# A change to a kernel

A Trainium2 kernel in raw Bass for eight cores. Each change is traced through the code before it is run; then its result is given, and at the end why.

## The inputs

From the reference program:

~~~python
D_MODEL = 1024
BATCH = 1
SEQ = 1024
DEPTH = 1
CHUNK = 64
PLE_DIM = 256
EPS = 1e-6
A_HEADS = 8
A_HEAD_DIM = 64
A_WIDTH = A_HEADS * A_HEAD_DIM
A_LOOKBACK = 8
A_BAND = A_LOOKBACK + 1
REL_CLIP = 128
N_REL = 2 * REL_CLIP + 1
B_HEADS = 4
B_KEY_DIM = 128
B_VAL_DIM = 128
B_QK_WIDTH = B_HEADS * B_KEY_DIM
B_V_WIDTH = B_HEADS * B_VAL_DIM
CONV_WIDTH = 4
B_CONV_CH = 2 * B_QK_WIDTH + B_V_WIDTH
D_FF = ((8 * D_MODEL // 3 + 255) // 256) * 256
N_BRANCH = 2
SPLIT_A = 3 * A_WIDTH
SPLIT_CONV = SPLIT_A + B_CONV_CH
SPLIT_Z = SPLIT_CONV + B_V_WIDTH
SPLIT_BETA = SPLIT_Z + B_HEADS
SPLIT_DECAY = SPLIT_BETA + B_HEADS
D_IN = SPLIT_DECAY + N_BRANCH * D_MODEL
kernel_name = "hybrid_chunked_attn_gated_deltanet_block"
_drawn_inputs = setup_inputs
def setup_inputs(seed: int = 0) -> dict:
    key = jax.random.key(seed)
    ks = jax.random.split(key, 24)
    f32 = jnp.float32
    def nrm(k, shape, scale):
        return jax.random.normal(k, shape, f32) * scale
    def gain(k, shape):
        return 1.0 + 0.1 * jax.random.normal(k, shape, f32)
    x = jax.random.normal(ks[0], (BATCH, SEQ, D_MODEL), f32)
    p = jax.random.normal(ks[1], (DEPTH, BATCH, SEQ, PLE_DIM), f32)
    g_mix = gain(ks[2], (DEPTH, D_MODEL))
    w_in = nrm(ks[3], (DEPTH, D_MODEL, D_IN), D_MODEL ** -0.5)
    conv_w = nrm(ks[4], (DEPTH, CONV_WIDTH, B_CONV_CH), CONV_WIDTH ** -0.5)
    a_log = jnp.log(jax.random.uniform(ks[5], (DEPTH, B_HEADS), f32, 1.0, 16.0))
    dt = jnp.exp(jax.random.uniform(ks[6], (DEPTH, B_HEADS), f32,
                                    np.log(1e-3), np.log(1e-1)))
    dt_bias = dt + jnp.log(-jnp.expm1(-dt))
    rel_bias = nrm(ks[7], (DEPTH, A_HEADS, N_REL), 0.1)
    w_onorm = gain(ks[8], (DEPTH, B_VAL_DIM))
    w_branch_a = nrm(ks[9], (DEPTH, A_WIDTH, D_MODEL), A_WIDTH ** -0.5)
    w_branch_b = nrm(ks[10], (DEPTH, B_V_WIDTH, D_MODEL), B_V_WIDTH ** -0.5)
    w_out = nrm(ks[11], (DEPTH, D_MODEL, D_MODEL), D_MODEL ** -0.5)
    g_ffn = gain(ks[12], (DEPTH, D_MODEL))
    w_gate_up = nrm(ks[13], (DEPTH, D_MODEL, 2 * D_FF), D_MODEL ** -0.5)
    w_down = nrm(ks[14], (DEPTH, D_FF, D_MODEL), D_FF ** -0.5)
    g_ple = gain(ks[15], (DEPTH, D_MODEL))
    w_ple_gate = nrm(ks[16], (DEPTH, D_MODEL, D_MODEL), D_MODEL ** -0.5)
    w_ple_proj = nrm(ks[17], (DEPTH, PLE_DIM, D_MODEL), PLE_DIM ** -0.5)
    g_final = gain(ks[18], (D_MODEL,))
    return {"x": x, "p": p, "g_mix": g_mix, "w_in": w_in, "conv_w": conv_w,
            "a_log": a_log, "dt_bias": dt_bias, "rel_bias": rel_bias, "w_onorm": w_onorm,
            "w_branch_a": w_branch_a, "w_branch_b": w_branch_b, "w_out": w_out,
            "g_ffn": g_ffn, "w_gate_up": w_gate_up, "w_down": w_down,
            "g_ple": g_ple, "w_ple_gate": w_ple_gate, "w_ple_proj": w_ple_proj,
            "g_final": g_final}
def setup_inputs(seed=0):
    import zlib
    import numpy as np
    out = dict(_drawn_inputs(seed))
    spreads = {}
    factors = {'rel_bias': 8.0, 'g_ple': 3.601}
    for name, (base, spread) in spreads.items():
        noise = np.random.default_rng([zlib.crc32(name.encode()), seed]).standard_normal(out[name].shape)
        drawn = base * np.exp(spread * noise) if base else spread * noise
        out[name] = __import__('jax').numpy.asarray(drawn.astype(out[name].dtype))
    for name, factor in factors.items():
        out[name] = (out[name] * factor).astype(out[name].dtype)
    return out
~~~

## The kernel

This version passes the check below. Parts that the changes do not touch are left out, as marked.

~~~python
import numpy as np
import concourse.bass as bass
from concourse import mybir
from contextlib import ExitStack
CORES, P, D = 8, 128, 1024
S = 1024
KT = D // P
HALF = KT // 2
TILES = S // P
OWN = S - P
A_HEADS, A_DIM, LOOKBACK, REL_CLIP, CHUNK = 8, 64, 8, 128, 64
PAIRS = A_HEADS // 2
# ... lines 13 to 18 stand in the diff
Q_COLS = P + 4
SUB = 32
ROUNDS = TILES // 2
# ... lines 22 to 27 left out
C_IDENT, C_ONES, C_CUM, C_MASK, C_ONORM, C_FOLD = 0, P, 2 * P, 3 * P, 4 * P, 5 * P
# ... lines 29 to 35 left out
THIRDS = ((0, OLD), (OLD, OLD + HALFW), (OLD + HALFW, S))
class Job:
    def __init__(self, kind, pieces, tokens=None, feature=None):
        self.kind, self.pieces, self.tokens, self.feature = kind, pieces, tokens, feature
        self.width = BANK if tokens is None else tokens[1] - tokens[0]
OWN_ORDER = (("conv_q", 0), ("key", 0), ("conv_q", 1), ("key", 1), ("query", 0), ("conv_q", 2), ("key", 2), ("query", 1),
             ("conv_q", 3), ("key", 3), ("query", 2), ("query", 3))
def early_jobs():
    jobs, n = [], 0
    def held(kind, feature, spans):
        nonlocal n
        for span in spans:
            jobs.append(Job(kind, [(n, k, k) for k in range(KT)], span, feature))
        n += 1
    for f in range(B_HEADS, FEATS):
# ... lines 51 to 58 stand in the diff
        else:
            held(kind, f, THIRDS[1:] if kind == "key" else ((OWN, S),))
# ... lines 61 to 64 left out
JOBS, N_EARLY = early_jobs()
Z_JOB = next(j for j, job in enumerate(JOBS) if job.kind == "z")
FIRST_MID = JOBS[Z_JOB].pieces[0][0]
def late_jobs(first):
    jobs, order, n = {}, [], first
# ... lines 70 to 75 left out
        for part in range(2):
# ... lines 77 to 93 left out
LATE, LATE_ORDER, N_BLOCKS = late_jobs(N_EARLY)
FIRST_LATE = LATE[("out", 0)].pieces[0][0]
# ... lines 96 to 102 stand in the diff
_last_use = {job_of(name).pieces[i][0]: (name, i) for name, i in _order}
for _name, _i in _order:
# ... lines 105 to 110 left out
        BLOCK_MARK[_b] = _count
    if _ends_job:
        JOB_MARK[_name] = _count
EARLY_RAW, WIDE_RAW, EARLY_W, MID_W, LATE_W = 2, 1 + TILES, 3, 4, 5
OLD_W = EARLY_W + MID_W + LATE_W
FIRST_OLD = 2 * B_HEADS
def raw_slot(n):
    return n % EARLY_RAW if n < N_WIDE else (n - N_WIDE + EARLY_RAW) % (EARLY_RAW + WIDE_RAW)
def w_slot(n):
# ... lines 120 to 126 stand in the diff
    turn = (n - FIRST_LATE) % (EARLY_W + LATE_W)
    if turn < LATE_W:
        return EARLY_W + MID_W + turn
    return (w_slot(FIRST_LATE - EARLY_W) + turn - LATE_W) % EARLY_W
# ... lines 131 to 133 left out
def weights_before(n):
    last = before(w_slot, n)[0]
# ... lines 136 to 140 left out
    if last is None and n >= FIRST_MID:
        return max(job.pieces[-1][0] for job in JOBS if job.kind in ("key", "value"))
# ... lines 143 to 148 stand in the diff
        n += 1
    return n
FIRST_JOBS = 3
ATTENTION_SLOTS = A_HEADS + 2
# ... lines 153 to 159 stand in the diff
    gates = [(j, i) for j in range(Z_JOB + 1, len(JOBS)) for i in range(KT)]
    steps += [gates[n:n + HALF] for n in range(0, 2 * KT, HALF)]
    gates = gates[2 * KT:]
# ... lines 163 to 166 left out
PIECES = steps_of_pieces()
ATTENTION0 = len(PIECES) - ATTENTION_SLOTS
ENDED = [[j for j, i in pieces if i == KT - 1] for pieces in PIECES]
_begun = [max((JOBS[j].pieces[i][0] for j, i in pieces), default=0) for pieces in PIECES]
BEGUN = [max(_begun[:n + 1]) for n in range(len(PIECES))]
CONV_JOBS = [j for j, job in enumerate(JOBS) if job.kind == "conv"]
# ... lines 173 to 190 stand in the diff
    def put(step, name, n=0):
        at.setdefault(step, []).append((name, n))
    put(1, "cols")
# ... lines 194 to 199 stand in the diff
    put(2, "silu", B_HEADS)
# ... lines 201 to 206 stand in the diff
        put(step + 3, "diag", h)
# ... lines 208 to 215 stand in the diff
        for k in range(begun, begun + count):
            put(step, "solve", k)
        begun += count
# ... lines 219 to 234 stand in the diff
        if t:
            put(c0 + 3 * t, "ks", t)
        put(c0 + 3 * t + 1, "tr", t)
        put(c0 + 3 * t + 2, "ds", t)
    last = c0 + 3 * (TILES - 1)
# ... lines 240 to 242 left out
    for n, step in enumerate((c0 + 10, c0 + 16, last + 2, last + 2)):
        put(step, "bias", n)
# ... lines 245 to 251 stand in the diff
               if what == name and (n < step or at < place))
WIDE_STEP = ATTENTION0 - 7
WEIGHTS_BY = []
for _step in range(len(PIECES)):
# ... lines 256 to 261 stand in the diff
    def freed(n):
        if n < N_WIDE:
# ... lines 264 to 266 left out
    first = N_WIDE + WIDE_RAW
    return sorted(range(EARLY_RAW, first), key=lambda n: (freed(n), n)) + list(range(first, N_BLOCKS))
RAW_ORDER = raw_order()
def hybrid_block(nc, x_t, x_own, p_t, blocks, consts_d, params_d, gains_d, bias_d, out_d, gc_rows):
    f32, f32r = mybir.dt.float32, mybir.dt.float32r
    ALU, ACT, AX = mybir.AluOpType, mybir.ActivationFunctionType, mybir.AxisListType
    ctx = ExitStack()
    with ctx:
        BASE, K = 16512, 1024
        PAD = CONV - 1
        def at(name, shape, dt, offset):
            return nc.alloc_sbuf_tensor_at(name, shape, dt, offset=BASE + int(offset) + (64 if offset >= 104 * K else 0))
        h_old = [at(f"h_old{n}", [P, KT, OLD], f32r, 12 * K * n) for n in range(2)]
        h_new = at("h_new", [P, 2, KT, WINDOW], f32r, 24 * K)
# ... lines 281 to 286 left out
        first_ones = at("first_ones", [P, P], f32, 152 * K)
        gc_t = at("gc_t", [MATS, P], f32, 153 * K)
# ... lines 289 to 295 stand in the diff
        qa = at("qa", [P, PAIRS, P], f32, 18 * K)
        qb = at("qb", [P, B_HEADS, P], f32, 20 * K)
        gcb = [at(f"gcb{n}", [P, TILES, P], f32, (114 + 4 * n) * K) for n in range(2)]
        dec7 = at("dec7", [P, B_HEADS, P], f32, 122 * K)
        squared = at("squared", [P, TILES, P], f32, 124 * K)
# ... lines 301 to 307 stand in the diff
        TTc = at("TTc", [P, MATS, SUB], f32, 203 * K)
        ROUND = 2 * B_HEADS
# ... lines 310 to 352 left out
        rstd_tok, neg_own = tiny("rstd_tok", 40), tiny("neg_own", 8)
# ... lines 354 to 370 left out
        def w_columns(n, a, part):
            w = w_part(n, a)
            return w[:, part, :] if EARLY_W <= w_slot(n) < EARLY_W + MID_W else w[:, part * BANK:(part + 1) * BANK]
# ... lines 374 to 376 left out
        ident = consts[:, C_IDENT:C_IDENT + P]
# ... lines 378 to 384 left out
        pair_a = ctx.enter_context(nc.psum_tensor("pair_a", [P, 2 * BANK], f32))
        one2 = ctx.enter_context(nc.psum_tensor("one2", [P, 2 * BANK], f32))
# ... lines 387 to 393 stand in the diff
            return bank.rearrange("p (m i) -> p m i", i=n)
        tok_ps, kk_ps = by_head(one2[:, :]), by_head(pair_b[:, :])
        turn_ps, state_ps = by_head(one[0]), by_head(one[1])
# ... lines 397 to 403 stand in the diff
            return [sem(n) for n in names.split()]
        params_loaded, consts_loaded, own_loaded, p_loaded, out_stored = sems(
            "params_loaded consts_loaded own_loaded p_loaded out_stored")
        x_loaded = [sem(f"x_loaded{k}") for k in range(KT)]
# ... lines 408 to 411 left out
        hi_made, lo_made, multiplied, emptied_dve, emptied_act = sems(
            "hi_made lo_made multiplied emptied_dve emptied_act")
        h_hi_made, h_lo_made, sq_act, sq_added, sum_ready, rstd_made, rows_made, cols_ready, cols_read = sems(
            "h_hi_made h_lo_made sq_act sq_added sum_ready rstd_made rows_made cols_ready cols_read")
        wg_zeroed, wg_hi, wg_made, g8_ready = sems("wg_zeroed wg_hi wg_made g8_ready")
# ... lines 417 to 432 stand in the diff
            "x_made x_sq xg_made hT_ready hT_hi hT_lo rstdx_made")
        sil_made, hid_made, hidT_ready, hidT_hi, hidT_lo, p_hi, p_lo, sig_made, out_act, out_dve, merge_read, gate_made, z_made = sems(
            "sil_made hid_made hidT_ready hidT_hi hidT_lo p_hi p_lo sig_made out_act out_dve merge_read gate_made z_made")
        def lo_wait(eng, n):
            eng.wait_ge(lo_made, n + 1)
# ... lines 438 to 444 stand in the diff
            nc.vector.tensor_tensor(w_part(n, 1), raw_block(n), w_part(n, 0).bitcast(f32), ALU.subtract).then_inc(lo_made, 1)
        class Ahead:
# ... lines 447 to 452 left out
        def bank_of(j):
            return banks[bank_number(j)]
        def job_done(eng, name):
            eng.wait_ge(multiplied, JOB_MARK[name])
        def emptied(eng, j):
            eng.wait_ge(emptied_act if EMPTIED_BY_ACT[j] else emptied_dve, EMPTIED[j])
# ... lines 459 to 462 left out
        def tile_of(t):
            return slice(t * P, (t + 1) * P)
        def window(tokens):
            return slice(tokens[0] - OLD, tokens[1] - OLD)
        def half_of(c):
            return slice(c * BANK, (c + 1) * BANK)
        def col(a, t, h):
            return a[:, t * B_HEADS + h:t * B_HEADS + h + 1]
        def cols(a, t):
            return a[:, t * B_HEADS:(t + 1) * B_HEADS].unsqueeze(2).to_broadcast([P, B_HEADS, P])
        def of_head(a, h):
            return a[:, :].rearrange("p (t h) -> p h t", h=B_HEADS)[:, h, :]
        def mats(r):
            return slice(ROUND * r, ROUND * (r + 1))
        def quarter(n):
            return slice(SUB * n, SUB * (n + 1))
        def tap(f, w):
            return params[:, P_CONV + CONV * f + w:P_CONV + CONV * f + w + 1]
        def moved(buf, s):
            return buf[:, PAD - s:PAD - s + S].rearrange("p (t i) -> p t i", i=P)
# ... lines 483 to 512 left out
        def _(pool):
# ... lines 514 to 517 left out
            for step in range(ATTENTION0):
                for name, n in STAGES[step]:
# ... lines 520 to 524 left out
                    if name == "kk":
                        pool.wait_ge(gcb_loaded[n % 2], 16 * (n // 2 + 1))
                        g.tensor_tensor(gcb[n % 2][:, :, :], gcb[n % 2][:, :, :],
                                        decay_mask.unsqueeze(1).to_broadcast([P, TILES, P]), ALU.add).then_inc(dtmp_made, 1)
                    if name == "diag":
                        pool.wait_ge(aT_made, n + 1)
# ... lines 531 to 537 stand in the diff
                            pool.wait_ge(tt_made, 1)
                            for T in T64:
# ... lines 540 to 552 left out
        def _(act):
# ... lines 554 to 585 left out
            A(rstd[:, :], rstd[:, :], ACT.Exp, scale=-0.5).then_inc(rstd_made, 1)
            def silu(f):
                act.wait_ge(conv_made, CONV_FEATURES.index(f) + 1)
                table("silu_and_others")
                dst = kvb[:, :, f, :] if f < FEATS else qb[:, f - FEATS, :]
                A(dst, dst, ACT.Silu).then_inc(silu_made, 1)
            def empty(j):
# ... lines 593 to 602 stand in the diff
                    A(z_unit[:, :], bank_of(j), ACT.Exp, scale=neg_own[:, 0:1]).then_inc(emptied_act, 1)
                else:
                    A(gate_sb[:, half_of(c - 1)], bank_of(j), ACT.Copy, scale=rstd_tok[:, 32:33]
                      ).then_inc(emptied_act, 1)
            def ended_before(step):
                if step:
# ... lines 609 to 618 stand in the diff
                    if name == "decay":
                        log_exp()
# ... lines 621 to 627 left out
                    if name == "cum":
                        log_exp()
                        act.wait_ge(gc_ready, 1)
                        A(gc_sb[:, :], one[1][:, 0:MATS], ACT.Copy).then_inc(gc_read, 1)
                        A(neg_gc[:, :], one[1][:, 0:MATS], ACT.Copy, scale=-1.0)
                        A(gam[:, :], one[1][:, 0:MATS], ACT.Exp).then_inc(gc_read, 1)
                        A(g_end[:, :], one[1][:, MATS:2 * MATS], ACT.Exp).then_inc(gc_read, 1)
                    if name == "gc":
                        act.wait_ge(gct_ready, 1)
                        A(gc_t[:, :], pair_b[0:MATS, 0:P], ACT.Copy).then_inc(gct_made, 1)
                        act.wait_ge(gct_made, 1)
                        act.dma_start(gc_rows, gc_t[:, :]).then_inc(gc_stored, 16)
                        log_exp()
                        act.wait_ge(gdiff_made, 1)
# ... lines 642 to 651 stand in the diff
                        A(of_head(rinv, n), of_head(ln_ss, n), ACT.Exp, scale=0.5).then_inc(r_made, 1)
                    if name == "prep":
                        log_exp()
                        act.wait_ge(dtmp_made, n + 1)
                        act.wait_ge(cb_made, n + 1)
                        own = TILES - 1
                        A(dec7[:, n, :], gcb[n % 2][:, own, :], ACT.Exp, bias=col(neg_gc, own, n))
# ... lines 659 to 664 stand in the diff
                        A(Ns32[quarter(3), :, :], n32_ps[1][quarter(3), :, :], ACT.Copy, scale=-1.0).then_inc(ns32_made, 1)
                    if name == "u32":
# ... lines 667 to 671 left out
                    if name == "n64":
                        act.wait_ge(n64_ready, n + 1)
                        A(Ns64[UPPER, :, :], n64_ps[UPPER, :, :], ACT.Copy, scale=-1.0).then_inc(ns64_made, 1)
# ... lines 675 to 688 stand in the diff
                            last = A(kvb[:, n, h, :], turn_ps[:, h, :], ACT.Copy, scale=col(rinv, n, h))
                        last.then_inc(vtok_made, 1)
# ... lines 691 to 708 left out
                    if name == "bias":
                        act.wait_ge(tr_ready, (3, 5, TILES, TILES)[n])
                        if n == A_HEADS // 2 - 1:
                            act.wait_ge(ds_ready, TILES - 1)
                        two = slice(2 * n, 2 * n + 2)
                        act.dma_start(bias[:, two, :], bias_d[:, two, :]).then_inc(bias_loaded[n], 16)
                    if name == "osum":
# ... lines 716 to 720 left out
                        A(ro[:, :], ln_o[:, :], ACT.Exp, scale=-0.5).then_inc(o_inv_made, 1)
                ahead.to(weights_by(step))
# ... lines 723 to 729 stand in the diff
                if u < A_HEADS:
                    act.wait_ge(max_made, u + 1)
                    if u >= 2:
                        act.wait_ge(prT_ready, u - 1)
                    A(pr[u % 2][:, :], sc[u % 2][:, :], ACT.Exp, bias=nmax[:, u % 2:u % 2 + 1],
                      accum_out=row_sum[:, u % 4:u % 4 + 1]).then_inc(pr_made, 1)
                if u == A_HEADS - 1:
                    act.wait_ge(yT_ready, 1)
                    A(yT[1][0][:, :, :], by_head(pair_a[:, half_of(1)]), ACT.Copy).then_inc(yT_hi, 1)
                if 1 <= u <= A_HEADS:
                    act.wait_ge(prT_ready, u)
                    if u >= 3:
                        act.wait_ge(oa_ready, u - 2)
# ... lines 743 to 833 left out
        def _(dve):
            V = nc.vector
            TTs, STT, TS = V.tensor_tensor, V.scalar_tensor_tensor, V.tensor_scalar
# ... lines 837 to 860 left out
                    add_squares(k - 3)
            ahead.to(EARLY_W - 1)
# ... lines 863 to 872 stand in the diff
                dve.drain()
                last = TS(dst, src[:, Q_COLS - P:], tap(f, CONV - 1), None, ALU.mult)
# ... lines 875 to 878 left out
            def empty(j):
                job, f = JOBS[j], JOBS[j].feature
                job_done(dve, j)
                src, norm = bank_of(j)[:, :job.width], rstd[:, job.tokens[0]:job.tokens[1]]
                if job.kind == "conv":
                    buf = convin[f % 2]
                    TTs(buf[:, PAD + job.tokens[0]:PAD + job.tokens[1]], src, norm, ALU.mult).then_inc(emptied_dve, 1)
                elif job.kind == "key":
                    TTs(ka[:, f, window(job.tokens)], src, norm, ALU.mult).then_inc(emptied_dve, 1)
                else:
                    more = bank_of(j)[:, job.width:2 * job.width]
                    if job.kind == "conv_q":
                        f -= FEATS
                        dst = cq[:, :]
                    else:
                        dst = qa[:, f, :]
                    V.tensor_copy(dst, more)
                    dve.drain()
                    TTs(dst, src, dst, ALU.add).then_inc(emptied_dve, 1)
                    dve.drain()
                    last = TTs(dst, dst, norm, ALU.mult)
                    if job.kind == "conv_q":
                        taps_of_query(qb[:, f, :], dst, FEATS + f).then_inc(conv_made, 1)
# ... lines 902 to 921 left out
            for step in range(ATTENTION0):
                if step < RECURSION0:
                    ahead.to(weights_by(step - 1))
                for name, n in STAGES[step]:
# ... lines 926 to 938 left out
                    if name == "taps":
                        taps(convin[n % 2], n).then_inc(conv_made, 1)
                    if name == "rates":
# ... lines 942 to 948 left out
                        STT(g4, g4, -1.0, per_head, ALU.mult, ALU.mult).then_inc(g_made, 1)
                    if name == "ends":
                        dve.wait_ge(gc_read, 3)
                        TTs(gdiff[:, :], one[1][:, MATS:2 * MATS], gc_sb[:, :], ALU.subtract).then_inc(gdiff_made, 1)
# ... lines 953 to 964 stand in the diff
                    if name == "prep":
                        dve.wait_ge(dec_made, n + 1)
                        dve.wait_ge(kk_ready, n + 1)
# ... lines 968 to 986 stand in the diff
                        V.transpose(Tc[:, :, :].rearrange("p m j -> p j m"), Y[:, :, :].rearrange("p i j -> p j i")
                                    ).then_inc(inv_made, 1)
                    if name == "ks":
                        dve.wait_ge(ks_ready, n)
                        dve.wait_ge(vtok_made, n + 1)
# ... lines 992 to 1135 left out
        def _(pe):
            mm, tr = nc.tensor.matmul, nc.tensor.transpose
            PASSES = ((0, 0), (0, 1), (1, 0))
            def marked(last, name, i):
                if (name, i) in MARKED:
                    last.then_inc(multiplied, 1)
            FIRST_LO = PASSES[1:]
            def piece(j, i, passes=PASSES):
                job = JOBS[j]
                n, part, k = job.pieces[i]
                first, end = i == 0, i == len(job.pieces) - 1
                if first or job.pieces[i - 1][0] != n:
# ... lines 1148 to 1156 stand in the diff
                    both = bank_of(j)[:, :2 * job.width].rearrange("p (a n) -> p a n", a=2)
                    if not first:
# ... lines 1159 to 1168 left out
            def gates(k, a):
                first, end = k + a == 0, k == KT - 1 and a == 1
# ... lines 1171 to 1198 left out
            def key(t):
                return lambda h: kvb[:, t, B_HEADS + h, :]
            last_query = max(j for j, job in enumerate(JOBS) if job.kind == "query")
# ... lines 1202 to 1208 stand in the diff
                rows = slice(A_DIM * (h % 2), A_DIM * (h % 2 + 1))
                for a, e in ((0, BANK), (BANK, WINDOW)):
                    last = mm(pair_a[:, a:e], qa[rows, h // 2, :], ka[rows, h // 2, a:e], start=True, stop=True)
                last.then_inc(sc_ready, 1)
            for step in range(ATTENTION0):
                for place, (name, n) in enumerate(STAGES[step]):
# ... lines 1215 to 1229 left out
                    if name == "tok":
# ... lines 1231 to 1239 left out
                        last.then_inc(tok_ready, 1)
                    if name == "kk":
                        if n:
                            pe.wait_ge(aT_made, n)
# ... lines 1244 to 1248 left out
                        last.then_inc(kk_ready, 1)
                    if name == "n32":
                        pe.wait_ge(inv_made, 1)
# ... lines 1252 to 1258 stand in the diff
                                last = mm(n32_ps[half][b, m, :], aT_all[a, ROUND * n + m, b], Tc[a, ROUND * n + m, :],
                                          start=True, stop=True)
# ... lines 1261 to 1272 left out
                    if name == "n64":
# ... lines 1274 to 1277 left out
                        else:
                            pe.wait_ge(aT_made, B_HEADS)
# ... lines 1280 to 1283 left out
                    if name == "u64":
                        pe.wait_ge(ns64_made, n + 1)
                        if n:
                            pe.wait_ge(tt_final, n)
                        for m in range(ROUND):
# ... lines 1289 to 1313 stand in the diff
                    if name == "tr":
                        pe.wait_ge(tt_final, n // 2 + 1)
                        if n:
                            pe.wait_ge(R_made, n)
# ... lines 1318 to 1323 stand in the diff
                        if n < TILES - 1:
                            heads(state_ps, lambda h: kdec_all[:, h, n, :], lambda h: w_[:, h, :], ds_ready)
# ... lines 1326 to 1328 left out
                    if name == "kq":
                        pe.wait_ge(silu_made, len(CONV_FEATURES))
# ... lines 1331 to 1343 left out
            def stream(name, x, out, start=0, end=None, begins=True, ends=True):
                pieces = LATE[name].pieces
                for i in range(len(pieces))[start:end]:
                    n, part, k = pieces[i]
# ... lines 1348 to 1460 left out
def held(w):
    k, n = w.shape[0] // P, w.shape[1] // P
    return w.reshape(k, P, n, P).transpose(2, 1, 0, 3).reshape(n, P, k * P)
def streamed(w):
    k, n = w.shape[0] // (2 * P), w.shape[1] // BANK
    return w.reshape(k, 2, P, n, BANK).transpose(3, 0, 2, 1, 4).reshape(n, k, P, 2 * BANK)
def kernel(**inputs):
    import concourse.bacc as bacc
    from concourse.bass_utils import run_bass_kernel_spmd
    a = {k: np.asarray(v) for k, v in inputs.items()}
# ... lines 1471 to 1477 stand in the diff
    o += 4 * qkv
    w_gates8 = w_in[:, o:o + 8].reshape(KT, P, 8).transpose(1, 0, 2).reshape(P, 8 * KT)
    gates = streamed(w_in[:, o + 8:o + 8 + 2 * D])
# ... lines 1481 to 1487 stand in the diff
        parts += [down[name[2], name[1]] if name[0] == "down" else late[name[0]][name[1], start // 2:end // 2]]
    blocks = np.concatenate([x.reshape(-1, P, 2 * BANK) for x in parts]).astype(f, copy=False)
# ... lines 1490 to 1494 left out
    taps = a["conv_w"][0].reshape(CONV, 3, B_HEADS, P)[:, [2, 1, 0]].reshape(CONV, 12, P)
# ... lines 1496 to 1509 left out
    for c in range(CORES):
        own = slice(c * P, (c + 1) * P)
        tokens = np.zeros((S, D), f)
# ... lines 1513 to 1520 left out
    aps = [nc.dram_tensor(n, v.shape, mybir.dt.float32, kind="ExternalInput").ap() for n, v in maps[0].items()]
    aps.append(nc.dram_tensor("out", (P, D), mybir.dt.float32, kind="ExternalOutput").ap())
    aps.append(nc.dram_tensor("gc_rows", (TILES * B_HEADS, P), mybir.dt.float32, kind="Internal").ap())
# ... lines 1524 to 1526 left out
~~~

## The check

Each version is built for the chip and then run in the instruction-level simulator with its race detector on. The run must end, and the outputs must be finite and agree with the reference within bounds. A version can fail by a data race, a semaphore race, a deadlock, NaN or inf, wrong values, a read of memory that it has not written, or a refusal by the build. The simulator fills memory that was never written with NaN and refuses most reads of bytes that still belong to an earlier tile.

## Change 1, to the kernel above

~~~diff
--- before.py
+++ after.py
@@ -13,6 +13,7 @@
 WINDOW = 5 * P
 OLD = S - WINDOW
 HALFW = WINDOW // 2
+VALUE_TILES = WINDOW // P
 BANK = 512
 B_HEADS, B_DIM, CONV = 4, 128, 4
 FEATS = 2 * B_HEADS
@@ -51,8 +52,9 @@
         held("conv", f, THIRDS)
     for f in range(B_HEADS):
         held("conv", f, THIRDS)
-    for f in range(PAIRS):
-        held("value", f, THIRDS[1:])
+    for t in range(VALUE_TILES):
+        jobs.append(Job("value", [(n + k // 2, k % 2, k) for k in range(KT)], None, t))
+    n += KT // 2
     for kind, f in OWN_ORDER:
         if kind == "conv_q":
             held(kind, FEATS + f, ((S - Q_COLS, S),))
@@ -96,7 +98,10 @@
 N_WIDE = FIRST_MID
 JOB_MARK, BLOCK_MARK, MARKED = {}, {}, set()
 _count = 0
-_order = [(j, i) for j in range(len(JOBS)) for i in range(KT)]
+VALUE_JOBS = [j for j, job in enumerate(JOBS) if job.kind == "value"]
+_order = [(j, i) for j in range(VALUE_JOBS[0]) for i in range(KT)]
+_order += [(j, i) for i in range(KT) for j in VALUE_JOBS]
+_order += [(j, i) for j in range(VALUE_JOBS[-1] + 1, len(JOBS)) for i in range(KT)]
 _order += [(name, i) for name, start, end in LATE_ORDER for i in range(start, end)]
 def job_of(name):
     return LATE[name] if isinstance(name, tuple) else JOBS[name]
@@ -120,7 +125,7 @@
     if n < FIRST_OLD:
         return n % EARLY_W
     if n < FIRST_MID:
-        return (2, 0, 1, OLD_W)[(n - FIRST_OLD) % (EARLY_W + 1)]
+        return (2, 0, OLD_W, 1)[(n - FIRST_OLD) % (EARLY_W + 1)]
     if n < FIRST_LATE:
         turn = (n - FIRST_MID) % (MID_W + EARLY_W)
         return EARLY_W + turn if turn < MID_W else (turn - MID_W + 2) % EARLY_W
@@ -143,6 +148,10 @@
     return last
 RAW_BEFORE = [before(raw_slot, n) for n in range(N_BLOCKS)]
 W_BEFORE = [weights_before(n) for n in range(N_BLOCKS)]
+LAST_OLD = max(j for j, job in enumerate(JOBS) if job.tokens is not None and job.tokens[0] < OLD)
+FIRST_IN_OLD = next(n for n in range(N_BLOCKS) if w_slot(n) == OLD_W)
+def mark_before(n):
+    return JOB_MARK[LAST_OLD] if n == FIRST_IN_OLD else BLOCK_MARK[W_BEFORE[n]]
 def makeable(b):
     n = 0
     while n + 1 < N_BLOCKS and (W_BEFORE[n + 1] is None or W_BEFORE[n + 1] <= b):
@@ -153,7 +162,11 @@
 def steps_of_pieces():
     steps = []
     for j in range(FIRST_JOBS, Z_JOB + 1):
-        if JOBS[j].kind in ("value", "key", "z"):
+        if JOBS[j].kind == "value":
+            if j == VALUE_JOBS[0]:
+                for i in range(KT):
+                    steps += [[(v, i) for v in VALUE_JOBS[:2]], [(v, i) for v in VALUE_JOBS[2:]]]
+        elif JOBS[j].kind in ("key", "z"):
             steps += [[(j, i) for i in range(HALF)], [(j, i) for i in range(HALF, KT)]]
         else:
             steps.append([(j, i) for i in range(KT)])
@@ -173,18 +186,21 @@
 LAST_THIRD = {JOBS[j].feature: n for n, j in enumerate(CONV_JOBS) if JOBS[j].tokens[1] == S}
 CONV_FEATURES = [JOBS[j].feature for j, job in enumerate(JOBS)
                  if job.kind == "conv_q" or job.kind == "conv" and job.tokens[1] == S]
-FOUR_BANKS = max(j for j, job in enumerate(JOBS) if job.kind == "value") - 1
 def bank_number(j):
-    return j % 4 if j < FOUR_BANKS else (j - FOUR_BANKS) % 2
+    if j <= VALUE_JOBS[-1]:
+        return (0, 4, 5, 6, 1)[JOBS[j].feature] if j in VALUE_JOBS else j % 4
+    return (j - VALUE_JOBS[-1] - 1) % 2
 ON_BANK_BEFORE = [max((m for m in range(j) if bank_number(m) == bank_number(j)), default=None) for j in range(len(JOBS))]
 EMPTIED_BY_ACT = [job.kind in ("value", "z", "gate") for job in JOBS]
 EMPTIED = [sum(1 for m in range(j + 1) if EMPTIED_BY_ACT[m] == EMPTIED_BY_ACT[j]) for j in range(len(JOBS))]
 def end_of(j):
     return next((n for n, js in enumerate(ENDED) if j in js), -1)
-HEAD_STEPS = (4, 8, 12, 15)
-INVERSE0 = 17
-SOLVES_AT = {19: 1, 20: 2, 22: 2, 23: 2, 24: 2, 25: 2, 26: 2, 27: 2, 28: 2, 29: 2, 30: 2, 31: 2, 32: 2, 33: 3, 34: 2}
-LEVELS0 = max(SOLVES_AT) + 3
+HEAD_STEPS = (4, 6, 9, 12)
+INVERSE0 = 15
+SOLVES_AT = {15: 1, 16: 4, 17: 4, 18: 4, 19: 4, 20: 4, 21: 2, 22: 2, 23: 2, 24: 2, 25: 1}
+TAPS_AT = {2: 31, 3: 37}
+SILUS_AT = (24, 24, 38, 40)
+LEVELS0 = 37
 RECURSION0 = LEVELS0 + 3
 def stages():
     at = {}
@@ -194,6 +210,7 @@
     put(1, "decay")
     put(1, "rates")
     put(1, "tap", B_HEADS)
+    put(1, "tap_end", B_HEADS)
     put(1, "taps", B_HEADS)
     put(2, "cum")
     put(2, "ends")
@@ -201,6 +218,8 @@
     put(3, "gc")
     for h, step in enumerate(HEAD_STEPS):
         put(step, "tok", h)
+        put(step, "ss", h)
+        put(step + 1, "norm", h)
         put(step + 1, "kdec", h)
         put(step + 1, "kk", h)
         put(step + 2, "prep", h)
@@ -208,8 +227,11 @@
     for f in range(1, B_HEADS):
         put(end_of(CONV_JOBS[3 * f + 2]) + 2, "silu", B_HEADS + f)
     for j in CONV_JOBS[5::3]:
-        put(end_of(j), "tap", JOBS[j].feature)
-        put(end_of(j) + 1, "taps", JOBS[j].feature)
+        f = JOBS[j].feature
+        step = TAPS_AT.get(f, end_of(j) + 1)
+        put(step - 1, "tap", f)
+        at.setdefault(step, []).insert(0, ("tap_end", f))
+        put(step, "taps", f)
     put(INVERSE0, "inv")
     begun = 1
     for step, count in SOLVES_AT.items():
@@ -219,16 +241,12 @@
     assert begun == SUB - 1
     put(max(SOLVES_AT) + 1, "back")
     for f in range(B_HEADS):
-        put(17 if f < 2 else 23, "silu", f)
+        put(SILUS_AT[f], "silu", f)
     r0 = LEVELS0
     for r in range(ROUNDS):
         put(r0 - 1 + 2 * r, "spread", r)
         for n, name in enumerate(("n32", "u32", "n64", "u64")):
             put(r0 + 2 * r + n, name, r)
-    values = [j for j, job in enumerate(JOBS) if job.kind == "value" and job.tokens[1] == S]
-    for f, j in enumerate(values):
-        put(end_of(j) + 4, "va", 2 * f)
-        put(end_of(j) + 5, "va", 2 * f + 1)
     c0 = RECURSION0
     for t in range(TILES):
         put(c0 + 3 * t - (1 if t else 0), "vtok", t)
@@ -245,7 +263,7 @@
     put(last + 3, "osum")
     put(ATTENTION0 - 1, "onorm")
     put(ATTENTION0 - 1, "score")
-    return [at.get(n, []) for n in range(ATTENTION0)]
+    return [sorted(at.get(n, []), key=lambda stage: stage[0] == "taps") for n in range(ATTENTION0)]
 STAGES = stages()
 def count_before(name, step, place):
     return sum(1 for n in range(step + 1) for at, (what, _) in enumerate(STAGES[n])
@@ -256,6 +274,8 @@
     _more = 3 if _step >= WIDE_STEP else 1
     WEIGHTS_BY.append(min(makeable(BEGUN[_step] - 1),
                           max(BEGUN[_step] + EARLY_W, WEIGHTS_BY[-1] + _more if _step else 0)))
+for _step in range(end_of(LAST_OLD) + 1, len(PIECES)):
+    WEIGHTS_BY[_step] = max(WEIGHTS_BY[_step], FIRST_IN_OLD)
 def weights_by(step):
     return WEIGHTS_BY[step] if step >= 0 else EARLY_W - 1
 def raw_order():
@@ -289,7 +309,6 @@
         rstd = at("rstd", [P, S], f32, 160 * K)
         kvb = at("kvb", [P, TILES, FEATS, P], f32, 64 * K)
         convin = [at(f"convin{n}", [P, PAD + S], f32, 96 * K + 4128 * n) for n in range(2)]
-        va_f = [buf[:, PAD:PAD + WINDOW] for buf in convin]
         cq = at("cq", [P, Q_COLS], f32, 121 * K)
         va_tok = at("va_tok", [P, 5, PAIRS * P], f32, 104 * K)
         ka = at("ka", [P, PAIRS, WINDOW], f32, 8 * K)
@@ -301,7 +320,6 @@
         aT_all = at("aT_all", [P, MATS, P], f32, 128 * K)
         kdec_all = at("kdec_all", [P, B_HEADS, TILES, P], f32, 144 * K)
         Lc = at("Lc", [P, MATS, SUB], f32, 203 * K)
-        X = at("X", [P, SUB, SUB], f32, 114 * K)
         Y = at("Y", [P, SUB, SUB], f32, 118 * K)
         solved = at("solved", [P, 256], f32, 124 * K)
         Tc = at("Tc", [P, MATS, SUB], f32, 114 * K)
@@ -387,7 +405,7 @@
         pair_b = ctx.enter_context(nc.psum_tensor("pair_b", [P, 2 * BANK], f32))
         acc = [acc2[:, n * BANK:(n + 1) * BANK] for n in range(2)]
         one = [one2[:, n * BANK:(n + 1) * BANK] for n in range(2)]
-        banks = [*acc, pair_a[:, 0:BANK], pair_a[:, BANK:2 * BANK]]
+        banks = [*acc, pair_a[:, 0:BANK], pair_a[:, BANK:2 * BANK], *one, pair_b[:, BANK:2 * BANK]]
         def by_head(bank):
             return bank.rearrange("p (h i) -> p h i", i=P)
         def blocks_of(bank, n):
@@ -397,7 +415,7 @@
         kq_ps, q_ps = by_head(pair_b[:, 0:BANK]), by_head(pair_b[:, BANK:2 * BANK])
         n32_ps = [blocks_of(pair_a[:, n * BANK:n * BANK + BANK // 2], SUB) for n in range(2)]
         u32_ps = [blocks_of(pair_a[:, n * BANK + BANK // 2:(n + 1) * BANK], SUB) for n in range(2)]
-        n64_ps, u64_ps = (blocks_of(pair_b[:, n * BANK:(n + 1) * BANK], 64) for n in range(2))
+        n64_ps = u64_ps = blocks_of(pair_b[:, 0:BANK], 64)
         def sem(name):
             return ctx.enter_context(nc.semaphore(name))
         def sems(names):
@@ -417,16 +435,16 @@
         rate_made, decay_in, decay_ln, g_made, gc_ready, gc_read, gct_ready, gct_made, gc_done, gdiff_made = sems(
             "rate_made decay_in decay_ln g_made gc_ready gc_read gct_ready gct_made gc_done gdiff_made")
         tap_made, conv_made, silu_made = sems("tap_made conv_made silu_made")
-        tok_ready, kk_ready, r_made, cb_made, dtmp_made, dec_made, kdec_made, aT_made, diag_made = sems(
-            "tok_ready kk_ready r_made cb_made dtmp_made dec_made kdec_made aT_made diag_made")
+        tok_ready, kk_ready, squares_made, ss_made, r_made, cb_made, dtmp_made, dec_made, kdec_made, aT_made, diag_made, ck_made = sems(
+            "tok_ready kk_ready squares_made ss_made r_made cb_made dtmp_made dec_made kdec_made aT_made diag_made ck_made")
         tt_made, inv_made, spread_made, t64_made, n32_ready, ns32_made, u32_ready, t32_made, n64_ready, ns64_made, u64_ready, tt_final = sems(
             "tt_made inv_made spread_made t64_made n32_ready ns32_made u32_ready t32_made n64_ready ns64_made u64_ready tt_final")
         v_ready, vtok_made, ks_ready, R_made, tr_ready, w_made, ds_ready, kept_made, state_made = sems(
             "v_ready vtok_made ks_ready R_made tr_ready w_made ds_ready kept_made state_made")
         kq_ready, q_made, pT_made, qs_ready, oq_made, gamq_made, o_made, o_inv_made, o_normed, yb_made = sems(
             "kq_ready q_made pT_made qs_ready oq_made gamq_made o_made o_inv_made o_normed yb_made")
-        va_ready, va_made, sc_ready, sc_read, max_made, pr_made, prT_ready, prT_made, oa_ready, ya_made = sems(
-            "va_ready va_made sc_ready sc_read max_made pr_made prT_ready prT_made oa_ready ya_made")
+        sc_ready, sc_read, max_made, pr_made, prT_ready, prT_made, oa_ready, ya_made = sems(
+            "sc_ready sc_read max_made pr_made prT_ready prT_made oa_ready ya_made")
         yT_ready, yT_hi, yT_lo, merged_made, mT_ready, mT_hi, mT_lo = sems(
             "yT_ready yT_hi yT_lo merged_made mT_ready mT_hi mT_lo")
         x_made, x_sq, xg_made, hT_ready, hT_hi, hT_lo, rstdx_made = sems(
@@ -438,7 +456,7 @@
         def make_hi(act, n):
             act.wait_ge(raw_loaded[raw_slot(n)], 16 * (RAW_BEFORE[n][1] + 1))
             if W_BEFORE[n] is not None:
-                act.wait_ge(multiplied, BLOCK_MARK[W_BEFORE[n]])
+                act.wait_ge(multiplied, mark_before(n))
             nc.scalar.activation(w_part(n, 0), raw_block(n), ACT.Copy).then_inc(hi_made, 1)
         def make_lo(dve, n):
             dve.wait_ge(hi_made, n + 1)
@@ -531,7 +549,8 @@
                         if n + 2 < B_HEADS:
                             load_gc(n + 2)
                         for q in range(4):
-                            g.tensor_copy(Lc[quarter(q), n::B_HEADS, :], aT_all[quarter(q), n::B_HEADS, quarter(q)])
+                            g.tensor_scalar(Lc[quarter(q), n::B_HEADS, :], aT_all[quarter(q), n::B_HEADS, quarter(q)],
+                                            -1.0, None, ALU.mult)
                         pool.drain().then_inc(diag_made, 1)
                     if name == "spread":
                         if n == 0:
@@ -593,10 +612,7 @@
                 job_done(act, j)
                 c = JOBS[j].feature
                 if JOBS[j].kind == "value":
-                    act.wait_ge(conv_made, CONV_FEATURES.index(2 + c % 2) + 1)
-                    if c >= 2:
-                        act.wait_ge(va_ready, 2 * c - 2)
-                    A(va_f[c % 2][:, window(JOBS[j].tokens)], bank_of(j)[:, :JOBS[j].width], ACT.Copy).then_inc(emptied_act, 1)
+                    A(va_tok[:, c, :], bank_of(j), ACT.Copy, scale=rstd_tok[:, 8 * c:8 * c + 1]).then_inc(emptied_act, 1)
                 elif c == 0:
                     log_exp()
                     A(z_sb[:, :], bank_of(j), ACT.Copy, scale=rstd_tok[:, 32:33])
@@ -609,10 +625,17 @@
                     return ENDED[step - 1]
                 return range(FIRST_JOBS)
             for step in range(ATTENTION0):
+                for j in ended_before(step):
+                    if j in VALUE_JOBS:
+                        empty(j)
                 for name, n in STAGES[step]:
                     if name == "tap":
                         emptied(act, CONV_JOBS[LAST_THIRD[n] - 1])
                         A(kvb[:, 0:5, n, :], moved(convin[n % 2], 0)[:, 0:5, :], ACT.Copy, scale=tap(n, CONV - 1)
+                          ).then_inc(tap_made, 1)
+                    if name == "tap_end":
+                        emptied(act, CONV_JOBS[LAST_THIRD[n]])
+                        A(kvb[:, 5:, n, :], moved(convin[n % 2], 0)[:, 5:, :], ACT.Copy, scale=tap(n, CONV - 1)
                           ).then_inc(tap_made, 1)
                     if name == "silu":
                         silu(n)
@@ -642,10 +665,10 @@
                         A(kds[:, :], gdiff[:, :], ACT.Exp).then_inc(gc_done, 1)
                     if name == "tok":
                         act.wait_ge(tok_ready, n + 1)
+                        A(squared[:, :, :], tok_ps, ACT.Square).then_inc(squares_made, 1)
+                    if name == "norm":
                         log_exp()
-                        for t in range(TILES):
-                            A(squared[:, t, :], tok_ps[:, t, :], ACT.Square, accum_out=col(ss, t, n))
-                        act.drain()
+                        act.wait_ge(ss_made, n + 1)
                         A(of_head(ln_ss, n), of_head(ss, n), ACT.Ln, bias=eps_col)
                         act.drain()
                         A(of_head(rk, n), of_head(ln_ss, n), ACT.Exp, scale=-0.5)
@@ -659,6 +682,11 @@
                         for t in range(TILES):
                             last = A(gcb[n % 2][:, t, :], gcb[n % 2][:, t, :], ACT.Exp, bias=col(c_b, t, n))
                         last.then_inc(dec_made, 1)
+                    if name == "diag" and n == B_HEADS - 1:
+                        act.wait_ge(ck_made, 1)
+                        for t in range(TILES):
+                            last = A(kdec_all[:, n, t, :], tok_ps[:, t, :], ACT.Copy, scale=col(c_k, t, n))
+                        last.then_inc(kdec_made, 1)
                     if name == "n32":
                         act.wait_ge(n32_ready, n + 1)
                         A(Ns32[quarter(1), :, :], n32_ps[0][quarter(1), :, :], ACT.Copy, scale=-1.0)
@@ -675,14 +703,6 @@
                     if name == "u64":
                         act.wait_ge(u64_ready, n + 1)
                         A(aT_all[LOWER, mats(n), UPPER], u64_ps[LOWER, :, :], ACT.Copy).then_inc(tt_final, 1)
-                    if name == "va":
-                        act.wait_ge(va_ready, n + 1)
-                        f = n // 2
-                        act.wait_ge(cols_read, 1)
-                        for tile in range(4) if n % 2 == 0 else range(4, 5):
-                            last = A(va_tok[:, tile, f * P:(f + 1) * P], turn_ps[:, tile % 4, :], ACT.Copy,
-                                     scale=rstd_tok[:, 8 * tile:8 * tile + 1])
-                        last.then_inc(va_made, 1)
                     if name == "vtok":
                         act.wait_ge(v_ready, n + 1)
                         for h in range(B_HEADS):
@@ -723,7 +743,7 @@
                 for j in ended_before(step):
                     if JOBS[j].kind == "conv_q":
                         silu(JOBS[j].feature)
-                    elif EMPTIED_BY_ACT[j]:
+                    elif EMPTIED_BY_ACT[j] and j not in VALUE_JOBS:
                         empty(j)
             log_exp()
             for u in range(ATTENTION_SLOTS):
@@ -863,10 +883,10 @@
             def taps(buf, f):
                 dst = kvb[:, :, f, :]
                 dve.drain()
-                dve.wait_ge(tap_made, LAST_THIRD[f] // 3 + 1)
-                TS(dst[:, 5:, :], moved(buf, 0)[:, 5:, :], tap(f, CONV - 1), None, ALU.mult)
+                dve.wait_ge(tap_made, 2 * (LAST_THIRD[f] // 3) + 2)
                 for s in range(1, CONV):
-                    dve.drain()
+                    if s > 1:
+                        dve.drain()
                     last = STT(dst, moved(buf, s), tap(f, CONV - 1 - s), dst, ALU.mult, ALU.add)
                 return last
             def taps_of_query(dst, src, f):
@@ -953,12 +973,18 @@
                         TS(ngam[:, :], gam[:, :], -1.0, None, ALU.mult)
                         dve.drain()
                         STT(lb[:, :], gc_sb[:, :], -1.0, lb[:, :], ALU.mult, ALU.subtract)
+                    if name == "ss":
+                        dve.wait_ge(squares_made, n + 1)
+                        V.tensor_reduce(of_head(ss, n), squared[:, :, :], AX.X, ALU.add).then_inc(ss_made, 1)
                     if name == "kdec":
                         dve.wait_ge(gc_done, 1)
                         dve.wait_ge(r_made, n + 1)
                         TTs(of_head(c_b, n), of_head(lb, n), of_head(ln_ss, n), ALU.subtract).then_inc(cb_made, 1)
                         TTs(of_head(c_w, n), of_head(beta, n), of_head(rk, n), ALU.mult)
-                        TTs(of_head(c_k, n), of_head(kds, n), of_head(rk, n), ALU.mult)
+                        last = TTs(of_head(c_k, n), of_head(kds, n), of_head(rk, n), ALU.mult)
+                        if n == B_HEADS - 1:
+                            last.then_inc(ck_made, 1)
+                            continue
                         dve.drain()
                         TTs(kdec_all[:, n, :, :], tok_ps, of_head(c_k, n).unsqueeze(2).to_broadcast([P, TILES, P]), ALU.mult
                             ).then_inc(kdec_made, 1)
@@ -968,19 +994,17 @@
                         TTs(aT_all[:, n::B_HEADS, :], kk_ps, gcb[n % 2][:, :, :], ALU.mult).then_inc(aT_made, 1)
                     if name == "inv":
                         dve.wait_ge(diag_made, B_HEADS)
-                        V.transpose(X[:, :, :], Lc[:, :, :].rearrange("p m i -> p i m"))
-                        dve.drain()
-                        TS(Y[:, :, :], X[:, :, :], -1.0, None, ALU.mult)
+                        V.transpose(Y[:, :, :], Lc[:, :, :].rearrange("p m i -> p i m"))
                         dve.drain()
                         V.memset(Y[:, :, :].rearrange("p i j -> p (i j)")[:, ::SUB + 1], 1.0)
                     if name == "solve":
                         rest = SUB - 1 - n
                         step_of = solved[:, 0:rest * n].rearrange("p (i j) -> p i j", j=n)
                         dve.drain()
-                        TTs(step_of, X[:, n + 1:, n:n + 1].to_broadcast([P, rest, n]),
+                        TTs(step_of, Y[:, n + 1:, n:n + 1].to_broadcast([P, rest, n]),
                             Y[:, n:n + 1, 0:n].to_broadcast([P, rest, n]), ALU.mult)
                         dve.drain()
-                        TTs(Y[:, n + 1:, 0:n], Y[:, n + 1:, 0:n], step_of, ALU.subtract)
+                        TTs(Y[:, n + 1:, 0:n], Y[:, n + 1:, 0:n], step_of, ALU.add)
                     if name == "back":
                         dve.drain()
                         V.transpose(TTc[:, :, :].rearrange("p m i -> p i m"), Y[:, :, :]).then_inc(tt_made, 1)
@@ -1148,9 +1172,13 @@
                     lo_wait(pe, n)
                 if first and ON_BANK_BEFORE[j] is not None:
                     emptied(pe, ON_BANK_BEFORE[j])
+                if first and j == VALUE_JOBS[1]:
+                    pe.wait_ge(kdec_made, B_HEADS)
+                    pe.wait_ge(aT_made, B_HEADS)
                 if job.tokens is None:
+                    own = tile_of(job.feature if job.kind == "value" else VALUE_TILES - 1)
                     for a, b in PASSES:
-                        last = mm(bank_of(j), h_new[:, a, k, OWN - OLD:WINDOW], w_columns(n, b, part),
+                        last = mm(bank_of(j), h_new[:, a, k, own], w_columns(n, b, part),
                                   start=(first and a + b == 0), stop=(end and a == 1))
                 elif job.kind in ("conv_q", "query"):
                     w = [w_part(n, a)[:, part * P:(part + 1) * P] for a in range(2)]
@@ -1202,7 +1230,6 @@
             def scores(h):
                 if h == 0:
                     emptied(pe, last_query)
-                    pe.wait_ge(va_made, 2 * PAIRS)
                     pe.wait_ge(tt_final, ROUNDS)
                 else:
                     pe.wait_ge(sc_read, h)
@@ -1252,7 +1279,7 @@
                         if n:
                             pe.wait_ge(t32_made, n)
                         else:
-                            emptied(pe, FOUR_BANKS - 1)
+                            emptied(pe, VALUE_JOBS[0] - 1)
                         for m in range(ROUND):
                             for half in range(2):
                                 a, b = quarter(2 * half), quarter(2 * half + 1)
@@ -1289,25 +1316,15 @@
                             last = mm(u64_ps[LOWER, m, :], Ns64[UPPER, m, :], aT_all[UPPER, ROUND * n + m, UPPER],
                                       start=True, stop=True)
                         last.then_inc(u64_ready, 1)
-                    if name in ("va", "vtok"):
-                        turned_values, turned_v = count_before("va", step, place), count_before("vtok", step, place)
-                        if turned_values:
-                            pe.wait_ge(va_made, turned_values)
-                        if turned_v:
-                            pe.wait_ge(vtok_made, turned_v)
-                        if name == "va":
-                            f = n // 2
-                            if n == 0:
-                                pe.wait_ge(kdec_made, B_HEADS)
-                            emptied(pe, max(j for j, job in enumerate(JOBS) if job.kind == "value" and job.feature == f))
-                            for tile in range(4) if n % 2 == 0 else range(4, 5):
-                                last = tr(turn_ps[:, tile % 4, :], va_f[f % 2][:, tile_of(tile)], ident)
-                            last.then_inc(va_ready, 1)
+                    if name == "vtok":
+                        pe.wait_ge(silu_made, FEATS)
+                        if n:
+                            pe.wait_ge(vtok_made, n)
                         else:
-                            pe.wait_ge(silu_made, FEATS)
-                            for h in range(B_HEADS):
-                                last = tr(turn_ps[:, h, :], kvb[:, n, h, :], ident)
-                            last.then_inc(v_ready, 1)
+                            emptied(pe, VALUE_JOBS[-1])
+                        for h in range(B_HEADS):
+                            last = tr(turn_ps[:, h, :], kvb[:, n, h, :], ident)
+                        last.then_inc(v_ready, 1)
                     if name == "ks":
                         pe.wait_ge(state_made, n)
                         heads(state_ps, key(n), lambda h: state[:, h, :], ks_ready)
@@ -1318,6 +1335,7 @@
                             heads(state_ps, lambda h: aT_all[:, n * B_HEADS + h, :], lambda h: R[:, h, :], tr_ready)
                         else:
                             pe.wait_ge(vtok_made, 1)
+                            emptied(pe, VALUE_JOBS[-1])
                             heads(state_ps, lambda h: aT_all[:, h, :], lambda h: kvb[:, 0, h, :], tr_ready)
                     if name == "ds":
                         pe.wait_ge(w_made, n + 1)
@@ -1471,7 +1489,8 @@
     f = np.float32
     w_in = a["w_in"][0]
     aw, qkv = A_HEADS * A_DIM, B_HEADS * B_DIM
-    qa, ka, va = (held(w_in[:, aw * n:aw * (n + 1)]) for n in range(3))
+    qa, ka = (held(w_in[:, aw * n:aw * (n + 1)]) for n in range(2))
+    va = streamed(w_in[:, 2 * aw:3 * aw])
     o = 3 * aw
     qb, kb, vb = (held(w_in[:, o + qkv * n:o + qkv * (n + 1)]) for n in range(3))
     z = streamed(w_in[:, o + 3 * qkv:o + 4 * qkv])
@@ -1481,7 +1500,7 @@
     wa, wb = streamed(a["w_branch_a"][0]), streamed(a["w_branch_b"][0])
     gu = a["w_gate_up"][0].reshape(D, 2, GROUPS, GROUP).transpose(0, 2, 1, 3).reshape(D, 2 * D_FF)
     up, down = streamed(gu), streamed(a["w_down"][0])
-    parts = [kb, vb, va, *({"conv_q": qb, "key": ka, "query": qa}[kind][n:n + 1] for kind, n in OWN_ORDER), z, gates]
+    parts = [kb, vb, va[0], *({"conv_q": qb, "key": ka, "query": qa}[kind][n:n + 1] for kind, n in OWN_ORDER), z, gates]
     late = {"branch_a": wa, "branch_b": wb, "out": streamed(a["w_out"][0]), "up": up,
             "proj": streamed(a["w_ple_proj"][0]), "ple": streamed(a["w_ple_gate"][0])}
     for name, start, end in LATE_ORDER:
~~~

### Trace

1. The hunks, in order.
 - Constants and jobs: `VALUE_TILES` = 5. Eight feature-major value jobs become five token-major jobs, sharing four blocks of two k each.
 - `_order`: value pieces are interleaved, with i outer and job inner.
 - `w_slot`: old blocks go to slots (2, 0, 12, 1). `mark_before` gives block 10 the mark of `LAST_OLD`.
 - `steps_of_pieces`: 16 value steps. `bank_number`: values take banks 0, 4, 5, 6, 1.
 - Schedule constants: `HEAD_STEPS`, `INVERSE0`, `SOLVES_AT`, `TAPS_AT`, `SILUS_AT`. New stages `tap_end`, `ss`, `norm`; stage `va` removed; `taps` sorted last in its step.
 - `WEIGHTS_BY`: at least 10 after job 21.
 - Buffers: `va_f` and `X` go. `banks` gains `one` and half of `pair_b`. `n64_ps` and `u64_ps` share a bank.
 - Semaphores: `squares_made`, `ss_made`, `ck_made` added; `va_ready`, `va_made` removed.
 - Pool: negated `Lc`. ACT: value evacuation, `tap_end`, one Square, `norm`, `kdec` of head 3. DVE: taps, `ss`, `kdec`, inverse on `Y`.
 - PE: value pieces, bank waits, `vtok` and `tr` waits. Host: `va` streamed.

2. Jobs and steps. Convs are jobs 0 to 23 (features 4 to 7, then 0 to 3, three thirds each). Values are 24 to 28. `conv_q` 0 is 29, key 0 is 30 and 31, `conv_q` 1 is 32. With `FIRST_JOBS` = 3, jobs 3 to 23 take steps 0 to 20, values take 21 to 36, job 29 takes 37, job 30 takes 38 and 39, job 31 takes 40 and 41, job 32 takes 42. Value jobs 24 and 25 end at step 35; 26, 27 and 28 at 36. The old eight jobs at two steps were also 16 steps, so `LEVELS0` = 37 and `RECURSION0` = 40 stand.

3. Marks. PE runs, per i, jobs 24, 25 and then 26, 27, 28, which is exactly `for i in range(KT) for j in VALUE_JOBS`. Block 8 serves i = 0 and 1, so its last use is (28, 1). Streamed part `k % 2` of block `n + k // 2` fits the host's `streamed`. This agrees.

4. Is slot 12 written while `h_old` is still read? The last job with `tokens[0] < OLD` is feature 3's first third, job 21. Jobs 22 and 23 start at OLD, and value pieces read `h_new`. The mark of job 21 suffices. The extra `WEIGHTS_BY` starts at step 19; block 8 replaces block 5 and block 9 replaces block 6, whose last job 20 ends at step 17. No cycle arises from that. The lines giving `W_BEFORE[10]` are left out.

5. PSUM banks. Job 24 follows 20 on bank 0, and 28 follows 21 on bank 1, through `ON_BANK_BEFORE`. Banks 4, 5, 6 hold `tok_ps` and half of `kk_ps`; PE waits `kdec_made` 4 and `aT_made` 4 before job 25's first piece, and 26 and 27 follow in the queue. `n32` waits job 23 before using `pair_a`. `vtok` 0 and `tr` 0 wait job 28's evacuation. `n64` and `u64` share a bank but use UPPER and LOWER partitions, which are different quadrants; the Trainium skill's PSUM page says different quadrants of one bank run clean together. Closed as far as the lines are printed.

6. `kdec_made` now has two incrementing engines. Can ACT's increment satisfy a wait meant for DVE's? ACT's follows `ck_made`, which follows `r_made` 4, hence `ss_made` 4 and `tok_ready` 4, after the earlier heads. Wait 4 needs all increments. `act.wait_ge(ck_made, 1)` closes this. `squared` is reused only after `norm` waited `ss_made` of the earlier head: toks at 4, 6, 9, 12, norms at 5, 7, 10, 13.

7. The inverse. `SOLVES_AT` sums to 1 + 20 + 8 + 1 = 30, so `begun` ends at 31 = SUB - 1. Solve n writes columns below n, so column n of `Y` still holds the negated original when solve n reads it. Subtracting X times Y equals adding the negated product. Writing `Y` over `gcb[1]` comes after `diag_made` 4, hence after head 3's `prep`. `solved` overlies `squared`, which was last read by `ss` 3 earlier on DVE. Values are unchanged.

8. Taps. ACT increments `tap_made` twice per feature, and DVE waits 2m + 2 for the feature at position m: 2, 4, up to 16. Features 2 and 3 are delayed to steps 31 and 37; their `convin` buffers have no later conv writer. `conv_made` on DVE stays in the order 4, 5, 6, 7, 0, 1, 2, 3, then 8 from job 29's evacuation, matching `CONV_FEATURES`.

9. Silus: does `silu_made` keep its meaning? ACT issues features 4 to 7 at steps 2, 4, 7, 10, and features 0 and 1 at step 24, giving 6. At step 38 the stage gives feature 2: count 7. At the end of step 38 the loop `for j in ended_before(step)` visits `ENDED[37]` = [29], a `conv_q`, and runs `silu(JOBS[j].feature)` with feature 8: count 8. `SILUS_AT[3]` = 40, so feature 3's silu comes two steps later: count 9.

10. What does PE read at step 40? `vtok` 0 is put at `c0` = 40. Its wait is `pe.wait_ge(silu_made, FEATS)`, value 8, already met by feature 8's silu on `qb`. It then runs `tr(turn_ps[:, h, :], kvb[:, n, h, :], ident)` for h = 0 to 3. For h = 3 that reads `kvb[:, 0, 3, :]`, which ACT's `A(dst, dst, ACT.Silu)` rewrites in place.

11. Does another edge put feature 3's silu ahead of `vtok` 0? `n` is 0, so the other wait is `emptied(pe, VALUE_JOBS[-1])`, issued by ACT at step 37. Before `vtok` in step 40 PE has `u64` 0, waiting `ns64_made` 1 from ACT's step 39, and `u32` 1, whose producer `n32` 1 is handled by ACT at step 39. Block 13 for job 31 is already in use since job 30 at step 38, so no weight wait reaches ACT's step 40. DVE's `taps` of feature 3 is ordered before feature 8's `conv_made`, but that orders the unactivated data only. Nothing orders the ACT write with the PE read. With the former silu steps 17 and 23, all eight `kvb` features came before any `conv_q`, so the count 8 named them all.

12. Consequence. PE may transpose unactivated, half-written or finished values of head 3, tile 0. A later `vtok` inherits some order through `vtok_made`, since ACT's `vtok` follows its silu 3, but the first does not. A detector sees an unordered write and read of the same SBUF bytes. The increments all come from ACT in queue order, so this is not an ambiguity among different engines' increments on the semaphore.

13. Remaining places. `va_tok` starts where `convin[1]` ends: 96K + 8256 = 104K + 64. Value evacuations read `rstd_tok` without the old `cols_read` wait; the writer is left out, though ACT's earlier waits on DVE's decay and `gdiff_made` work plausibly order it. Pool's `tensor_scalar` uses SBUF only.

14. Weighing. Arithmetic, marks and banks hold on the printed lines. The missing order between feature 3's silu at step 40 and `vtok` 0 at step 40 is present on every schedule, and no earlier refusal or cycle is seen. The forecast is a data race on `kvb` feature 3; if it went undetected, wrong values could follow.

Verdict before the run: it fails with a data race (chance of passing: 5 in 100).

### Result

The version failed with a data race.

~~~text
RaceCondition: Single-core race (core 0)
READ(kvb_66) without proper synchronization with prior op WRITE(kvb_66) which is Activation instruction #152, but this READ is only synchronized with Activation instructions through #151.
Prior Instruction I-840 : ACT Activation wait:S[conv_made]>=8 out=[dt.float32@kvb_66_set+384:[[8192, 128], [1024, 8], [1, 128]]] in=[dt.float32@kvb_66_set+384:[[8192, 128], [1024, 8], [1, 128]], 0, 1, 0] func=ActivationFunctionType.Silu  update:S[silu_made]++1
Current Instruction I-3698 :  PE Matmult out=[dt.float32@one2_set+384:[[1024, 128], [1, 128]]] in=[dt.float32@consts_137_set:[[648, 128], [1, 128]], dt.float32@kvb_66_set+384:[[8192, 128], [1, 128]]] start_tensor_calc=True stop_tensor_calc=True is_transpose=True tile_size=(128, 128) tile_position=(0, 0)  update:S[v_ready]++1
~~~

## Trying a fix

Steps 10 and 11 found this fault: I-840 is feature 3's silu, I-3698 reads `kvb` offset 384, and #151, the last ordered, is likely feature 8's silu. One repair is to put feature 3 among `FEATS` counts; doing so in `SILUS_AT` keeps that wait's meaning everywhere.

~~~diff
--- before.py
+++ after.py
@@ -200,5 +200,5 @@
 SOLVES_AT = {15: 1, 16: 4, 17: 4, 18: 4, 19: 4, 20: 4, 21: 2, 22: 2, 23: 2, 24: 2, 25: 1}
 TAPS_AT = {2: 31, 3: 37}
-SILUS_AT = (24, 24, 38, 40)
+SILUS_AT = (24, 24, 38, 38)
 LEVELS0 = 37
 RECURSION0 = LEVELS0 + 3
~~~

At step 38 the stages issue the silus of features 2 and 3, counts 7 and 8, before the ended-job loop issues feature 8's, count 9. The wait for `FEATS` before `vtok` 0 then covers all of `kvb`. The new risk is a cycle: ACT now waits for `conv_made` 8 two steps earlier, but DVE's `taps` of feature 3 stands at step 37 and needs only ACT's `tap_end` of that step. A fault hidden later in left-out lines remains possible. Chance of passing: 87 in 100.

The patched version passed the check.

The run confirms the cure in the checker; the patched version was not run on a chip. One guess is false: "#151, the last ordered, is likely feature 8's silu". ACT issues the `Ns64` and `Ns32` copies of step 39 between that silu and #152, so #151 is likely such a copy, which rests on a left-out wait. The patch gives up only feature 3's two-step delay; `FEATS` still depends on hand-set steps.

## Why change 1 failed

A count names whichever increments came first; this rule comes from the code. In the kernel before the change, the silus at steps 17 and 23 put all eight `kvb` features ahead of any `conv_q`, so 8 named them all. A chip could read values of head 3 that are not yet activated (not run, and dependent on timing): the Trainium skill's overview calls unsynchronised access to the same memory a real hazard.

The trace in hindsight. The forecast of a data race was right. Steps 9 to 11 decided it, and their counts hold.

Step 13 is false: "`va_tok` starts where `convin[1]` ends: 96K + 8256". `convin[1]` starts at 96K + 4128 and holds 1027 × 4 = 4108 bytes, so it ends at 96K + 8236, 20 bytes below `va_tok`; the two still do not overlap. Step 4 is false in one detail: only job 22 starts at `OLD`, while job 23 starts at `OLD + HALFW`. Both lie in the window, so its conclusion about job 21 stands.

Steps 4 and 5 rested on left-out `W_BEFORE` and bank lines, and step 13 guessed that earlier waits cover the removed `cols_read` wait. The patched version keeps those lines and passes, which settles them for the checker only. No run showed a second fault.

To carry over. When a schedule change moves one producer among several that increment one semaphore, list the increments in the producing engine's new issue order and recompute each wait that uses a fixed count to name particular data.
